# A change to a kernel

A Trainium2 kernel in Tile. Each change is traced through the code before it is run; then its result is given, and at the end why.

## The inputs

From the reference program:

~~~python
D_MODEL = 1024
BATCH = 1
SEQ = 256
DEPTH = 1
CHUNK = 64
P_DIM = 256
SB_HEAD_DIM = 64
SB_WIDTH = 3 * D_MODEL // 8
SB_HEADS = SB_WIDTH // SB_HEAD_DIM
SB_QBLOCK = 128
ML_HEADS = 4
ML_WIDTH = 3 * D_MODEL // 8
ML_HEAD_DIM = ML_WIDTH // ML_HEADS
CONV_K = 4
SGU_WIDTH = D_MODEL - SB_WIDTH - ML_WIDTH
SGU_GROUPS = 4
SGU_GROUP_DIM = SGU_WIDTH // SGU_GROUPS
SGU_BLOCK = 128
IN_SPLITS = (SB_WIDTH, SB_WIDTH, SB_WIDTH, ML_WIDTH, ML_WIDTH, ML_WIDTH, ML_WIDTH, ML_HEADS, ML_HEADS, SGU_WIDTH, SGU_WIDTH)
N_IN = 3 * SB_WIDTH + 4 * ML_WIDTH + 2 * ML_HEADS + 2 * SGU_WIDTH
N_GROUPS = 4
EXPERTS_PER_GROUP = 8
N_EXPERTS = N_GROUPS * EXPERTS_PER_GROUP
TOP_K = 2
D_EXPERT = D_MODEL // 4
MOE_BLOCK = 512
EPS = 1e-6
F32 = jnp.float32
CONV_WIDTH = D_MODEL
CONV_TAPS = 31
DIFF_HEADS = 8
DIFF_HEAD_DIM = 64
DIFF_V_DIM = 2 * DIFF_HEAD_DIM
QK_WIDTH = DIFF_HEADS * 2 * DIFF_HEAD_DIM
ATTN_WIDTH = DIFF_HEADS * DIFF_V_DIM
ROPE_THETA = 500000.0
Q_BLOCK = 128
TOP_K_2 = 8
def setup_inputs(seed=0):
    out = dict(first_inputs(seed))
    for name, value in second_inputs(seed + 1).items():
        if name != "x":
            out[name + "_2"] = value
    return out
def setup_inputs(seed=0):
    import zlib
    import numpy as np
    out = dict(_drawn_inputs(seed))
    spreads = {}
    factors = {'conv_b': 3.664,
     'igate_b': 46.644,
     'sgu_ln_b': 3.869,
     'router_gb': 3.415,
     'router_eb': 2.961,
     'ple_norm_g': 2.904,
     'norm1_g_2': 2.667,
     'conv_dw_b_2': 4.176,
     'conv_ln_g_2': 3.118,
     'conv_ln_b_2': 7.364,
     'b_pw2_2': 5.397,
     'q_norm_g_2': 4.268,
     'k_norm_g_2': 5.502,
     'lambda_q1_2': 124.96,
     'lambda_k1_2': 124.312,
     'lambda_q2_2': 7.469,
     'lambda_k2_2': 4.346,
     'subln_g_2': 2.757}
    for name, (base, spread) in spreads.items():
        noise = np.random.default_rng([zlib.crc32(name.encode()), seed]).standard_normal(out[name].shape)
        drawn = base * np.exp(spread * noise) if base else spread * noise
        out[name] = __import__('jax').numpy.asarray(drawn.astype(out[name].dtype))
    for name, factor in factors.items():
        out[name] = (out[name] * factor).astype(out[name].dtype)
    return out
~~~

## The kernel

This version passes the check below. Parts that the changes do not touch are left out, as marked.

~~~python
from contextlib import ExitStack
import concourse.bass as bass
import concourse.tile as tile
from concourse import mybir
from concourse._compat import with_exitstack
F32 = mybir.dt.float32
F32R = mybir.dt.float32r
BF16 = mybir.dt.bfloat16
I32 = mybir.dt.int32
AF = mybir.ActivationFunctionType
OP = mybir.AluOpType
AX = mybir.AxisListType
# ... lines 13 to 25 left out
D = 1024
EPS = 1e-6
BIG = 1e30
NOT_IN = 512.0
PAD = -1e38
RING = 6
EXTRA = (2, 3, 3)
# ... lines 33 to 38 stand in the diff
MAGIC = 12582912.0
INV_FREQ = [500000.0 ** (-2.0 * j / 16) for j in range(8)]
SHAPES = {
    "p64": [(0, 0, 64, 0), (1, 64, 64, 0)],
    "q32": [(i, 32 * i, 32, 0) for i in range(4)],
# ... lines 44 to 50 left out
def plan(nfix, kinds, ranks):
# ... lines 52 to 54 left out
    for kind in kinds:
# ... lines 56 to 59 left out
        elif kind == "M":
            groups += [(q, "d211")]
            place += [next(ranks["D"])] + [next(ranks["E"]) for _ in range(2)]
        elif kind == "B":
            groups += [(q, "s128")]
            place += [next(ranks["B"])]
        elif kind == "C":
            groups += [(q, "m96")]
            place += [next(ranks["C"]), next(ranks["E"])]
        elif kind == "D":
            groups += [(q, "p64")]
            place += [next(ranks["D"]) for _ in range(2)]
        else:
            groups += [(q, "q32")]
            place += [next(ranks["E"]) for _ in range(4)]
# ... lines 75 to 78 left out
GROUPS1, PLACE1 = plan(NFIX[32], "EDEEEEE", {"D": range(2), "E": range(2, 26)})
GROUPS2, PLACE2 = plan(NFIX[64], "MMDMMCDMAMDCMCDMCDBMCCCE",
                       {"A": [0], "B": [1], "C": range(2, 10), "D": range(10, 29), "E": range(29, 58)})
def tables():
    import numpy as np
    p = np.arange(128)
    cols, where = [], {}
    def put(name, a):
        a = np.asarray(a, np.float32)
        a = np.broadcast_to(a, (128, a.shape[-1])) if a.ndim == 1 else a
        where[name] = (sum(c.shape[1] for c in cols), a.shape[1])
        cols.append(a)
    for sh, segs in SHAPES.items():
# ... lines 92 to 95 left out
        put("t" + sh, t)
        put("m" + sh, m)
    for E, groups, place in ((32, GROUPS1, PLACE1), (64, GROUPS2, PLACE2)):
        e = np.arange(E)
        fixed = e < NFIX[E]
        put(f"place{E}", np.array(place))
        put(f"kmul{E}", np.where(fixed, 0, 64))
        put(f"kadd{E}", np.where(fixed, -1 - e, 63 - e))
        pe = np.minimum(p, E - 1)
        put(f"kmulc{E}", np.where(fixed, 0, 64)[pe][:, None])
        put(f"kaddc{E}", np.where(fixed, -1 - e, 63 - e)[pe][:, None])
        put(f"ecol{E}", pe[:, None])
# ... lines 108 to 113 left out
        put(f"cap{E}", cap)
        put(f"mem{E}", mem)
    return np.ascontiguousarray(np.concatenate(cols, axis=1)), where
MIXED2 = [(nm, j) for names, js in (("qkv", (0,)), ("qkv", (1,)), (("ga",), (0, 1)), ("qkv", (2,)), ("qkv", (3,)),
                                    (("gc",), range(4)), (("ga",), (2, 3))) for j in js for nm in names]
class Stream:
    def __init__(self, nc, pool, n):
        self.nc, self.rings = nc, [(pool, n, [], 1 << 30)]
        self.todo, self.idx = [], {}
        self.tiles, self.issued, self.limit = {}, 0, 1 << 30
        self.freed = set()
    def add(self, key, src, shape):
        self.idx[key] = len(self.todo)
        self.todo.append((key, src, shape))
    def extra(self, pool, n, last):
        self.rings.append((pool, n, [], self.idx[last]))
        self.pump()
    def pump(self):
        while self.issued < min(len(self.todo), self.limit):
# ... lines 133 to 137 left out
            key, src, shape = self.todo[self.issued]
# ... lines 139 to 146 left out
            used.append(self.issued)
            self.issued += 1
    def get(self, key):
        assert self.idx[key] < self.issued, key
        return self.tiles[key]
    def free(self, *keys):
        for k in keys:
            self.tiles.pop(k)
            self.freed.add(self.idx[k])
        self.pump()
# ... lines 157 to 159 left out
def two_blocks(ctx, tc, I, out):
    nc = tc.nc
    V, S, P, PE = nc.vector, nc.scalar, nc.gpsimd, nc.tensor
    def l0(name):
        a = I[name]
        return a[0]
    ring_p = ctx.enter_context(tc.tile_pool(name="ring", bufs=RING, reuse_waits="tile"))
    cst = ctx.enter_context(tc.tile_pool(name="cst", bufs=1, reuse_waits="tile"))
    res = ctx.enter_context(tc.tile_pool(name="res", bufs=1, reuse_waits="tile"))
    sm = ctx.enter_context(tc.tile_pool(name="sm", bufs=3, reuse_waits="tile"))
    gd = ctx.enter_context(tc.tile_pool(name="gd", bufs=1, space=bass.MemoryType.DRAM, reuse_waits="tile"))
    ps_w = ctx.enter_context(tc.tile_pool(name="ps_w", bufs=4, space=PSUM, reuse_waits="tile"))
    ctx.enter_context(tc.manual_schedule())
    def wk(shape, name="wk", dt=F32):
        return ps_w.tile(shape, dt, name=name, tag="wk")
# ... lines 175 to 180 left out
    def fk(shape, name="fk"):
        return banks["f"].tile(shape, F32, name=name, tag="fk")
    def ak(shape, name="ak"):
        return banks["a"].tile(shape, F32, name=name, tag="ak")
    st = Stream(nc, ring_p, RING)
# ... lines 186 to 194 stand in the diff
        st.add(("sq", j), cols(w_in, 256 * j, 256), (8, 256))
    st.add(("va", 0), cols(w_in, 768, 256), (8, 256))
# ... lines 197 to 207 stand in the diff
        st.add(("wo", j), [(0, 3, w_out[:, 0:3, c]), (3, 2, w_out[:, 6:8, c]), (5, 3, w_out[:, 3:6, c])], (8, 256))
    add_ada(1)
    add_ada(2)
    w_gate, w_up, w_down = l0("w_gate"), l0("w_up"), l0("w_down")
    order = {}
    def expert(w, q, eng=mybir.EngineType.SP):
        if q < NFIX[w.shape[0]]:
            return w[q]
        e = nc.values_load(order[w.shape[0]][0:1, q:q + 1], engines=[eng], min_val=0, max_val=w.shape[0] - 1)
        return w[bass.ds(e, 1)].rearrange("a r c -> (a r) c")
# ... lines 218 to 224 left out
    def down_of(name, q, k, f, last):
        if not last:
            return st.get((name, q))[:, k, 512 * f:512 * f + 512]
        return st.get((name, q - q % 4 + 2 * f + q % 4 // 2))[:, 2 * (q % 2) + k]
    keys1 = []
    for q0, sh in GROUPS1:
        if len(keys1) == len(GROUPS1) - 1:
            st.add(("pp", 0), l0("ple_proj_w").rearrange("(k p) c -> p k c", p=128), (2, 1024))
        qs = range(q0, q0 + SHAPES[sh][-1][0] + 1)
        keys1.append([[(n, q) for n in "gu" for q in qs], [("d", q) for q in qs]])
# ... lines 235 to 239 left out
    st.limit = st.idx[("g", NFIX[32])]
    for j in range(4):
        st.add(("pg", j), cols(l0("ple_gate_w"), 256 * j, 256), (8, 256))
    add_ada(3)
    w_in2 = l0("w_in_2")
    for j in range(4):
        st.add(("cb", j), cols(w_in2, 1024 + 256 * j, 256), (8, 256))
        st.add(("ca", j), cols(w_in2, 256 * j, 256), (8, 256))
    for nm, j in MIXED2:
        c0 = {"q": 2048, "k": 3072, "v": 4096, "gc": 5120, "ga": 6144}[nm]
        st.add((nm, j), cols(w_in2, c0 + 256 * j, 256), (8, 256))
    for m in (4, 5):
        add_ada(m)
    for nm, w in (("pw", "w_pw2_2"), ("wo2", "w_out_2")):
        for j in range(4):
            st.add((nm, j), l0(w).rearrange("(k p) c -> p k c", p=128)[:, :, 256 * j:256 * j + 256], (8, 256))
    w_gu, w_dn = l0("w_exp_gu_2"), l0("w_exp_down_2")
    w_sh = {"gu": l0("w_sh_gu_2"), "dn": l0("w_sh_down_2")}
# ... lines 258 to 266 left out
    for q0, sh, *again in GROUPS2:
        qs = range(q0 + len(again), q0 + SHAPES[sh][-1][0] + 1)
        keys2.append([[("gu", q, j) for j in range(2) for q in qs], [("dn", q) for q in qs]])
# ... lines 270 to 274 left out
    for i, g in enumerate(GROUPS2[:-1]):
        if len(GROUPS2[i + 1]) > 2:
            (gu, dn), (gu1, dn1) = keys2[i], keys2[i + 1]
            n, n1 = len(gu) // 2, len(gu1) // 2
            keys2[i], keys2[i + 1] = [[], []], [gu[:n] + gu1[:n1] + gu[n:] + gu1[n1:], dn + dn1]
# ... lines 280 to 285 stand in the diff
    def load(name, shape, src):
        t = cst.tile(shape, F32, name=name)
        P.dma_start(out=t, in_=src)
        return t
    def kcol(name):
        return l0(name).rearrange("(p k) -> p k", k=8)
# ... lines 292 to 294 left out
    t1 = ph.enter_context(tc.tile_pool(name="t1", bufs=2, reuse_waits="tile"))
    split = {}
    split["pool"] = ph.enter_context(tc.tile_pool(name="split1", bufs=AHEAD + 1, reuse_waits="tile"))
    mid_st, early = ph.enter_context(ExitStack()), ph.enter_context(ExitStack())
# ... lines 299 to 304 stand in the diff
    ident = cst.tile([128, 128], F32, name="ident")
    V.tensor_scalar(ident, jp, 0.0, None, op0=OP.is_equal)
    gn1 = load("gn1", [128, 8], kcol("norm1_g"))
# ... lines 308 to 314 stand in the diff
        P.tensor_scalar(t[:, :n], ms, scale, EPS, op0=OP.mult, op1=OP.add)
        P.tensor_tensor(dst, t[:, :n], halfneg[:, :n], op=OP.pow)
    def mean_sq(pool, ms, x, n):
        j = pool.tile([128, D], BF16, name="junk", tag="junk")
        S.activation(j[:, :n], x[:, 0], AF.Square, scale=float(n) ** -0.5, accum_out=ms[:, 0:1])
        j2 = pool.tile([128, D], BF16, name="junk2", tag="junk2")
# ... lines 321 to 331 left out
    def normed(pool, x, name, sq=None, tag="xp", junk=None, r=None):
        if r is None:
            r = inv_rms(pool, x, sq, junk)
        xp = pool.tile([128, 2, 8, 128], F32, name=name, tag=tag, bufs=1)
        for k in (0, 4):
            for tt in range(2):
                src = x[:, tt].rearrange("t (p k) -> t k p", k=8)[:, k:k + 4]
                if tt == 0:
                    V.tensor_scalar(xp[:, tt, k:k + 4], src, r[:, 0:1], None, op0=OP.mult)
                else:
                    S.activation(xp[:, tt, k:k + 4], src, AF.Copy, scale=r[:, 1:2])
        return xp
    def inv_rms(pool, x, sq=None, junk=None):
        ms = sm.tile([128, 2], F32, name="ms")
        if sq is None:
            mean_sq(junk or pool, ms, x, D)
# ... lines 348 to 350 left out
        rsqrt_small(r, ms, 1.0 if sq is None else 1.0 / D, 2)
        return r
    def turned(xp, ks=range(8)):
        for k in ks:
            ps = wk([128, T], "tr")
            for tt in range(2):
                PE.transpose(ps[:, 128 * tt:128 * tt + 128], xp[:, tt, k, :], ident)
            yield k, ps
    def to_T(xp, dst, g, b=None):
        for k, ps in turned(xp):
# ... lines 361 to 372 left out
    def to_parts(xp, x, g=None, ks=range(8)):
        for k, ps in turned(xp, ks):
            if g is None:
                S.activation(x[0][:, k], ps, AF.Copy)
                V.tensor_tensor(x[1][:, k], ps, x[0][:, k].bitcast(F32), op=OP.subtract)
            else:
                S.activation(x[0][:, k], ps, AF.Copy, scale=g[:, k:k + 1])
                V.scalar_tensor_tensor(x[1][:, k], ps, g[:, k:k + 1], x[0][:, k].bitcast(F32),
                                       op0=OP.mult, op1=OP.subtract)
    todo = []
    def fill(n=1):
        for _ in range(min(n, len(todo))):
            for prep, _ in todo[:AHEAD + 1]:
                prep()
            todo.pop(0)[1]()
            tick()
    def ready(n, eng):
        split["eng"] = eng
        for prep, _ in todo[:n]:
# ... lines 392 to 394 left out
    def defer(n, fn):
        later.append([n, fn])
# ... lines 397 to 402 left out
    def settle():
        while later:
            later.pop(0)[1]()
    def piece(prep, run):
        state = []
        def once():
            if not state:
                state.append(prep())
        todo.append((once, lambda: run(state[0])))
    def parts(w, free=None):
# ... lines 413 to 416 left out
        split.get("eng", V).tensor_tensor(lo, w, hi.bitcast(F32), op=OP.subtract)
        if free:
            st.free(free)
        return hi, lo
    def dense(key, evac, mms, bank=fk):
        ps = []
        def run(w, i):
            if i == 0:
                ps.append(bank([128, 2, 256]))
            mms(ps[0], w, i)
            if i == 1:
                evac(ps[0])
        return [(lambda i=i: parts(st.get(key)[:, 4 * i:4 * i + 4], key if i == 1 else None), lambda w, i=i: run(w, i))
                for i in range(2)]
    def queue(*pieces):
        for p in pieces:
            piece(*p)
    def crossed(a, b, *rest):
        return [a[0], b[0], a[1], b[1]] + [p for r in rest for p in r]
    def dense_tok(x, key, n, evac, bank=fk):
        def mms(ps, w, i):
            for tt in range(2):
                for k in range(4):
                    xs = [x[j][:, 4 * i + k, 128 * tt:128 * tt + 128] for j in range(2)]
                    for m, (a, b) in enumerate(((0, 0), (1, 0), (0, 1))):
                        PE.matmul(ps[:, tt, :n], lhsT=xs[a], rhs=w[b][:, k], skip_group_check=True,
                                  start=(i + tt + k + m == 0), stop=(i == 1 and k == 3 and m == 2))
        return dense(key, lambda ps: evac(ps[:, :, :n]), mms, bank)
    def dense_feat(x, key, m, nb, evac):
        def mms(ps, w, i):
            for b in range(nb):
                for k in range(4):
                    for z, (a, c) in enumerate(((0, 0), (0, 1), (1, 0))):
                        PE.matmul(ps[:m, b], lhsT=w[a][:, k, m * b:m * b + m], rhs=x[c][:, 4 * i + k],
# ... lines 451 to 459 stand in the diff
    wsl = e1.tile([128, 4, 128], F32, name="wsl")
    P.dma_start(out=wsl, in_=l0("sgu_w").rearrange("g t s -> t g s"))
    bsl = e1.tile([4, 128], F32, name="bsl")
    P.dma_start(out=bsl, in_=l0("sgu_b"))
    ifb = a1.tile([8, 1], F32, name="ifb")
    P.dma_start(out=ifb[0:4], in_=l0("igate_b").rearrange("(p k) -> p k", k=1))
    P.dma_start(out=ifb[4:8], in_=l0("fgate_b").rearrange("(p k) -> p k", k=1))
    where = tables()[1]
    tab = [cst.tile(list(I["tables"].shape), F32, name="tab")]
    P.dma_start(out=tab[0], in_=I["tables"])
    def iotas(pool):
        tab[1:] = [pool.tile([128, T], F32, name="iot"), pool.tile([128, 64], F32, name="iot0")]
        P.iota(tab[1], pattern=[[1, T]], base=0, channel_multiplier=0, allow_small_or_imprecise_dtypes=True)
        P.iota(tab[2], pattern=[[1, 64]], base=-int(NOT_IN), channel_multiplier=0, allow_small_or_imprecise_dtypes=True)
# ... lines 474 to 480 left out
    gcat = cst.tile([128, 8], F32, name="gcat")
    for k, n, nm in ((0, 3, "sb_out_g"), (3, 2, "sgu_out_g"), (5, 3, "mnorm_g")):
        P.dma_start(out=gcat[:, k:k + n], in_=l0(nm).rearrange("(k p) -> p k", p=128))
    P.tensor_scalar(gcat[:, 5:8], gcat[:, 5:8], 0.5, None, op0=OP.mult)
    gn2 = load("gn2", [128, 8], kcol("norm2_g"))
    gple = load("gple", [128, 8], kcol("ple_norm_g"))
    gn1b = load("gn1b", [128, 8], kcol("norm1_g_2"))
    gn2b = load("gn2b", [128, 8], kcol("norm2_g_2"))
    bada = load("bada", [128, 6, 8], l0("b_ada_2").rearrange("(m p k) -> p m k", p=128, k=8))
    rw1 = cst.tile([128, 8, 64], F32, name="rw1", tag="rw")
    P.memset(rw1, 0.0)
    P.dma_start(out=rw1[:, :, 0:4], in_=l0("router_gw").rearrange("(p k) c -> p k c", k=8))
    P.dma_start(out=rw1[:, :, 12:44], in_=l0("router_ew").rearrange("(p k) c -> p k c", k=8))
    rb1 = cst.tile([128, 44], F32, name="rb1")
    P.memset(rb1[:, 4:12], PAD)
    P.dma_start(out=rb1[:, 0:4], in_=bcast_rows(l0("router_gb")))
    P.dma_start(out=rb1[:, 12:44], in_=bcast_rows(l0("router_eb")))
# ... lines 498 to 504 left out
    guv = e1.tile([128, 2, 2, 256], F32, name="guv")
    cin = e1.tile([96, 8, 3 + T], F32, name="cin")
# ... lines 507 to 517 left out
    def put_va(ps):
        S.activation(vaT, ps[:, 0], AF.Copy)
        defer(1, turn_va)
# ... lines 521 to 525 left out
    def put_vo(j, ps):
# ... lines 527 to 529 left out
        elif j == 1:
# ... lines 531 to 535 left out
    def gates(w):
        ps = wk([8, T], "if")
        for k in range(8):
            for m, (a, b) in enumerate(((0, 0), (0, 1), (1, 0))):
                PE.matmul(ps, lhsT=w[a][:, k], rhs=xs[b][:, k], start=(k + m == 0), stop=(k == 7 and m == 2))
        V.tensor_scalar(zrow, ps, ifb, None, op0=OP.add)
        defer(1, turn_gates)
    def turn_gates():
        ps = wk([128, 2, 8], "if")
# ... lines 545 to 551 left out
        V.tensor_tensor(lo, wif, hi.bitcast(F32), op=OP.subtract)
        return hi, lo
    def put_cv(j, ps):
        S.activation(cin[:, 2 * j:2 * j + 2, 3:], ps, AF.Copy)
        for i in (2 * j, 2 * j + 1):
            V.tensor_scalar(cacc[:, i], cin[:, i, 3:], cvT[:, i, 3:4], cvT[:, i, 4:5], op0=OP.mult, op1=OP.add)
        for tap in range(3):
            for i in (2 * j, 2 * j + 1):
                V.scalar_tensor_tensor(cacc[:, i], cin[:, i, tap:tap + T], cvT[:, i, tap:tap + 1],
# ... lines 561 to 566 stand in the diff
        queue(*dense_feat(xs, ("sq", j), 128, 2, lambda ps, j=j: put_sq(j, ps)))
    queue(*dense_tok(xs, ("va", 0), 256, lambda ps: V.tensor_copy(va[:, :, 0:256], ps)))
    queue(*dense_feat(xs, ("va", 1), 128, 1, put_va))
# ... lines 570 to 581 stand in the diff
    V.tensor_scalar(negge, jp, 0.0, -BIG, op0=OP.is_le, op1=OP.mult)
    neggt = cst.tile([128, 128], BF16, name="neggt")
    V.tensor_scalar(neggt, jp, 0.0, -BIG, op0=OP.is_lt, op1=OP.mult)
    neglt = cst.tile([128, 128], BF16, name="neglt")
    V.tensor_scalar(neglt, jp, 0.0, -BIG, op0=OP.is_gt, op1=OP.mult)
    mlt = cst.tile([128, 128], F32, name="mlt")
    V.tensor_scalar(mlt, jp, 0.0, None, op0=OP.is_gt)
    onesb = cst.tile([128, 128], BF16, name="onesb")
    V.memset(onesb, 1.0)
    zerob = cst.tile([128, 128], BF16, name="zerob")
    V.memset(zerob, 0.0)
    rank_in = cst.tile([128, T], BF16, name="rank_in")
    V.memset(rank_in[:, 128:T], 1.0)
    V.scalar_tensor_tensor(rank_in[:, 0:128], ident, -NOT_IN, mlt, op0=OP.mult, op1=OP.add)
    twice = cst.tile([128, 64], F32, name="twice")
    V.tensor_tensor(twice, ident[:, 0:64], ident[:, 64:128], op=OP.add)
    nge = cst.tile([128, 128], F32, name="nge")
    V.tensor_scalar(nge, jp, 0.0, -1.0, op0=OP.is_le, op1=OP.mult)
    nle = cst.tile([128, 128], F32, name="nle")
    V.tensor_scalar(nle, jp, 0.0, -1.0, op0=OP.is_ge, op1=OP.mult)
    nones = cst.tile([128, 128], F32, name="nones")
    V.memset(nones, -1.0)
    fill(8)
    wsT = e1.tile([128, 4, 128], F32, name="wsT")
    ps = wk([128, 4, 128], "ws")
# ... lines 607 to 610 left out
    ps = wk([128, 4], "bs")
    PE.transpose(ps, bsl, ident[0:4, 0:4])
    bsT = e1.tile([128, 4], F32, name="bsT")
    V.tensor_copy(bsT, ps)
    fill(2)
    yp = a1.tile([128, 2, 8, 128], F32, name="yp", tag="xp")
# ... lines 617 to 621 left out
    def sgu_a():
        mu = e1.tile([128, 8], F32, name="mu")
        V.tensor_reduce(mu, vg, axis=AX.X, op=OP.add)
        V.tensor_scalar(mu, mu, -1.0 / 64, None, op0=OP.mult)
        V.tensor_tensor(vg, vg, mu[:, :, None].to_broadcast([128, 8, 64]), op=OP.add)
        vsq = e1.tile([128, 8, 64], F32, name="vsq", tag="junk2")
        S.activation(vsq, vg, AF.Square)
        vv = a1.tile([128, 8], F32, name="vv")
        V.tensor_reduce(vv, vsq, axis=AX.X, op=OP.add)
        vr = e1.tile([128, 8], F32, name="vr")
        rsqrt_small(vr, vv, 1.0 / 64, 8)
        sg["vr"] = vr
    def sgu_b():
        V.tensor_tensor(vg, vg, sg["vr"][:, :, None].to_broadcast([128, 8, 64]), op=OP.mult)
        P.tensor_tensor(vt, vt, sgul[:, 0:1].to_broadcast([128, 2, 256]), op=OP.mult)
        P.tensor_tensor(vt, vt, sgul[:, 1:2].to_broadcast([128, 2, 256]), op=OP.add)
    def sgu_c():
# ... lines 639 to 641 left out
        yc = e1.tile([128, 4, 2, 64], F32, name="yc", tag="wsl")
        V.tensor_tensor(yc, px, bsT[:, :, None, None].to_broadcast([128, 4, 2, 64]), op=OP.add)
        yct = e1.tile([128, 2, 4, 64], F32, name="yct")
# ... lines 645 to 647 left out
        mean_sq(e1, ms, yct.rearrange("p t g c -> p t (g c)"), 256)
# ... lines 649 to 658 left out
        S.activation(lt, lt, AF.Exp, scale=-1.0)
        S.activation(lt, lt, AF.Ln, bias=1.0)
        V.scalar_tensor_tensor(lf, zf, 0.0, lt, op0=OP.min, op1=OP.subtract)
# ... lines 662 to 685 left out
        V.tensor_tensor(nm, nFs, negM, op=OP.add)
# ... lines 687 to 697 left out
    pya = [ak([128, 384], "pya") for _ in range(2)]
    sb = {}
    def sb_a(hd):
# ... lines 701 to 708 left out
        S.activation(e, e, AF.Exp, scale=-1.0)
        S.activation(e, e, AF.Ln, bias=1.0)
        sp = t1.tile([128, 3, 128], F32, name="sb_sp", bufs=3)
        V.scalar_tensor_tensor(sp, z, 0.0, e, op0=OP.max, op1=OP.add)
        V.tensor_tensor(sp[:, 0::2], sp[:, 0::2], mlt[:, None, :].to_broadcast([128, 2, 128]), op=OP.mult)
# ... lines 714 to 716 left out
        PE.matmul(z, lhsT=nge, rhs=sp, start=False, stop=False, skip_group_check=True)
# ... lines 718 to 722 left out
        sb[hd] = a
    def sb_c(hd):
        a = sb.pop(hd)
        v0, v1 = va[:, 0, 64 * hd:64 * hd + 64], va[:, 1, 64 * hd:64 * hd + 64]
        PE.matmul(pya[0][:, 64 * hd:64 * hd + 64], lhsT=a[:, 0], rhs=v0, start=True, stop=True)
# ... lines 728 to 770 stand in the diff
        pw = wk([128, 3, 128], "pw")
        sel = ident[0:4, hd:hd + 1].to_broadcast([4, 128])
        PE.matmul(pw[:, 0:2], lhsT=sel, rhs=gt["negM"], start=True, stop=False, skip_group_check=True)
        PE.matmul(pw[:, 2], lhsT=sel, rhs=gt["negM"][:, 128:256], start=False, stop=False, skip_group_check=True)
        PE.matmul(pw[:, 0], lhsT=identb, rhs=neggt, start=False, stop=False, skip_group_check=True)
        PE.matmul(pw[:, 2], lhsT=identb, rhs=neggt, start=False, stop=True, skip_group_check=True)
# ... lines 777 to 781 left out
        S.activation(wd[:, 0:2], pw[:, 0:2], AF.Exp, bias=gt["gcol"][:, 0, hd:hd + 1])
        S.activation(wd[:, 2], pw[:, 2], AF.Exp, bias=gt["gcol"][:, 1, hd:hd + 1])
# ... lines 784 to 786 left out
    def ml_b(hd):
        sw = mm.pop(hd)
        if not pn:
            pn.extend(ak([128, 4, 97], "pn") for _ in range(2))
# ... lines 791 to 794 left out
    wo = [dense_tok(ys, ("wo", j), 256, lambda ps, j=j: put_wo(j, ps), bank=fk if j < 2 else ak) for j in range(4)]
# ... lines 796 to 799 left out
    def put_ya():
        ms = sm.tile([128, 2], F32, name="ms")
        j1 = m1.tile([128, D], BF16, name="junk", tag="junk")
        for tt in range(2):
            S.activation(j1[:, :384], pya[tt], AF.Square, scale=384.0 ** -0.5, accum_out=ms[:, tt:tt + 1])
        r = sm.tile([128, 2], F32, name="rstd")
        rsqrt_small(r, ms, 1.0, 2)
# ... lines 807 to 813 stand in the diff
                fill()
        S.preload_act_table_set("natural_log_exp_and_others")
    def next_ring(old, name, n, stack, last):
        old.close()
        pool = tc.tile_pool(name=name, bufs=n, side="right", reuse_waits="tile")
        st.extra(stack.enter_context(pool), n, last)
    fill(2)
    sgu_a()
    fill(1)
# ... lines 823 to 831 stand in the diff
        if i == 6:
            S.preload_act_table_set("exp_and_others")
            S.activation(osig, osig, AF.Tanh, scale=0.5)
        if 6 <= i:
            ml_a(i - 6)
        fill()
        if 0 <= i - 8:
            ml_b(i - 8)
        if 0 <= i - 1 < 6:
            sb_b(i - 1)
        if i < 9:
            fill()
        if 0 <= i - 2 < 6:
            sb_c(i - 2)
        if i in also:
            also[i]()
        if i == 7:
            put_ya()
            next_ring(mid_st, "ring1c", EXTRA[2], last_ring, ("d", 25))
        if i == 8:
            queue(*[w[0] for w in wo])
    ml_b(2)
    ml_b(3)
    to_parts(yp, ys, gcat, range(5))
    hb = [t1.tile([128, 4, 96], F32, name="hb", tag="sb_e") for _ in range(2)]
    hsq = [t1.tile([128, 4, 96], F32, name="hsq", tag="sb_sp", bufs=3) for _ in range(2)]
# ... lines 858 to 863 left out
    for tt in range(2):
        V.tensor_tensor(hb[tt], pn[tt][:, :, 0:96], den[:, tt, :, None].to_broadcast([128, 4, 96]), op=OP.mult)
        S.activation(hsq[tt], hb[tt], AF.Square)
    fill(len(todo) - 2)
# ... lines 868 to 871 left out
    for tt in range(2):
        V.tensor_tensor(hb[tt], hb[tt], hr[:, tt, :, None].to_broadcast([128, 4, 96]), op=OP.mult)
        V.scalar_tensor_tensor(mixed(tt, 5, 3), osig[:, tt], 1.0, hb[tt].rearrange("t g c -> t (g c)"),
                               op0=OP.add, op1=OP.mult)
    fill(2)
    ada2 = ada(2, wk)
    queue(*ada2[:2])
    to_parts(yp, ys, gcat, range(5, 8))
    queue(*[w[1] for w in wo])
    queue(*ada2[2:])
    fill(len(todo) - 2)
    next_ring(ph, "ring1d", 1, last_ring, ("d", 25))
    dp.close()
    def tok_parts(xp, hi, lo):
        P.tensor_copy(hi[:, 1], xp[:, 1])
        P.tensor_tensor(lo[:, 1], xp[:, 1], hi[:, 1].bitcast(F32), op=OP.subtract)
        S.activation(hi[:, 0], xp[:, 0], AF.Copy)
        V.tensor_tensor(lo[:, 0], xp[:, 0], hi[:, 0].bitcast(F32), op=OP.subtract)
    def start_y(y):
        for tt in range(2):
            for f in range(2):
                PE.matmul(y[tt][f], lhsT=zerob, rhs=onesb[:, None, :].to_broadcast([128, 4, 128]), start=True, stop=False,
                          skip_group_check=True)
    def router(pool, xT, w):
        ps = wk([128, T], "rt")
# ... lines 897 to 922 left out
        ps = wk([128, 2, 64], "pos")
# ... lines 924 to 931 left out
    def sorted_experts(k, tp, E, ng, pos_e, posT_e, selb, W_e, limit):
# ... lines 933 to 963 left out
        st.limit = limit
# ... lines 965 to 983 left out
        pw = wk([128, 512], "wq")
        for tt in range(2):
            PE.transpose(pw[0:E, 128 * tt:128 * tt + 128], W_e[:, tt], ident)
        WT = tp.tile([E, T], F32, name="WT", tag="hh", bufs=1)
        V.tensor_copy(WT, pw[0:E, 0:256])
        yield r
        pw = wk([128, 512], "wq")
        for tt in range(2):
            PE.matmul(pw[:, E * tt:E * tt + E], lhsT=WT[:, 128 * tt:128 * tt + 128], rhs=perm, start=True, stop=True)
        W = k.tile([128, 2, E], F32, name="Wq")
        V.tensor_copy(W, pw[:, 0:2 * E].rearrange("p (a b) -> p a b", a=2))
        r.update(pos=pos, posT=posT, cnt=cnt, flag=flag, W=W)
        yield r
    def moe(E, k_pool, tp, groups, xhi, xlo, pos_e, posT_e, selb, W_e, gc, bc, y, gate_of, up_of, gu_of, down_of, keys,
# ... lines 998 to 1013 left out
        def dispatch(s):
            d = tp.tile([128, 2, 256], F32R, name="disp")
            for j in range(2):
                for qi, off, w, base in SG[2 * s + j]:
                    q = groups[2 * s + j][0] + qi
                    V.tensor_tensor(d[:, :, 128 * j + off:128 * j + off + w],
                                    (iot if s else tab[2])[:, None, base:base + w].to_broadcast([128, 2, w]),
                                    (so["pos"] if s else pos_e)[:, :, q:q + 1].to_broadcast([128, 2, w]), op=OP.is_equal)
# ... lines 1022 to 1034 left out
        def dispT(g):
# ... lines 1036 to 1039 left out
            for qi, off, w, base in SG[g]:
                PE.matmul(ps[off:off + w, 0:256], lhsT=identb[:E, q0 + qi:q0 + qi + 1].to_broadcast([E, w]),
# ... lines 1042 to 1053 left out
        def gate_up(g, between=lambda: None):
# ... lines 1055 to 1057 left out
            if gu_of:
                for k in range(8):
# ... lines 1060 to 1063 left out
                    if k == 3:
                        st.free(*keys(g)[0][:len(keys(g)[0]) // 2])
            else:
                for part, of in ((0, gate_of), (1, up_of)):
# ... lines 1068 to 1073 left out
                    if part == 0:
                        st.free(*keys(g)[0][:len(keys(g)[0]) // 2])
            GU[g] = ps
        def act(g):
            ps = GU.pop(g)
            sg = tp.tile([128, 256], F32, name="sg", bufs=1)
            S.activation(sg, ps[:, 0:256], AF.Silu)
# ... lines 1081 to 1085 left out
        def trans(g):
            hh = GU.pop(g)
# ... lines 1088 to 1119 left out
        def spill(e, base, room):
# ... lines 1121 to 1125 left out
            V.scalar_tensor_tensor(d, so["pos"][:, :, e:e + 1].to_broadcast([128, 2, 64]), -float(base),
                                   iot[:, None, 0:64].to_broadcast([128, 2, 64]), op0=OP.add, op1=OP.is_equal)
# ... lines 1128 to 1132 left out
            PE.matmul(pd[:, 0:256], lhsT=identb[:E, e:e + 1].to_broadcast([E, 128]), rhs=so["posT"], start=True, stop=True)
# ... lines 1134 to 1136 left out
            V.tensor_tensor(xg, ps, gc[:, :, None].to_broadcast([128, 8, 64]), op=OP.mult)
            if bc is not None:
                V.tensor_tensor(xg, xg, bc[:, :, None].to_broadcast([128, 8, 64]), op=OP.add)
# ... lines 1140 to 1148 left out
            S.activation(sg[64:128], pu[0:64, 0:256], AF.Silu)
# ... lines 1150 to 1198 left out
        for g in range(NG):
# ... lines 1200 to 1209 left out
            st.free(*keys(g)[0][len(keys(g)[0]) // 2:])
# ... lines 1211 to 1222 left out
            st.free(*keys(g)[1])
# ... lines 1224 to 1238 left out
        P.dma_start(out=t, in_=src)
        return t
    def load_pre():
        pre["rw2"] = cst.tile([128, 8, 64], F32, name="rw2", tag="rw")
        P.dma_start(out=pre["rw2"], in_=l0("w_router_2").rearrange("(p k) c -> p k c", k=8))
        stage = pr.tile([128, D], F32, name="stage", tag="finalg")
        pre["pin"] = stage[:, 0:512].rearrange("t (a c) -> t a c", a=2)
        P.dma_start(out=pre["pin"], in_=I["p"][0, 0].rearrange("(a t) c -> t a c", a=2))
        crow = pr.tile([34, D], F32, name="crow", tag="pT")
        P.dma_start(out=crow[0:31], in_=l0("conv_dw_2"))
# ... lines 1249 to 1253 left out
        for i, nm in enumerate(("q_norm_g_2", "k_norm_g_2")):
            P.dma_start(out=pre["qkg"][:, i], in_=bcast_rows(l0(nm)[0:16]))
            for m in range(2):
                P.dma_start(out=pre["gturn"][64 * m:64 * m + 64, i:i + 1], in_=l0(nm).rearrange("(p k) -> p k", k=1))
        pre["sub"] = prload("sub", [128, 128], bcast_rows(l0("subln_g_2")))
        pre["lam4"] = stage[:, 512:768].rearrange("t (a c) -> t a c", a=4)
        for i, nm in enumerate(("lambda_q1_2", "lambda_k1_2", "lambda_q2_2", "lambda_k2_2")):
            P.dma_start(out=pre["lam4"][:, i], in_=bcast_rows(l0(nm)))
        pre["posi"] = pr.tile([128, 2], I32, name="posi")
        P.dma_start(out=pre["posi"], in_=l0("positions_2").rearrange("(a t) -> t a", a=2))
    def pre_a():
        dwT = pr.tile([128, 8, 34], F32, name="dwT")
        ps = wk([128, 8, 34], "dw")
# ... lines 1267 to 1270 left out
        ps = wk([128, 2, T], "tr")
# ... lines 1272 to 1288 left out
    def pre_b():
# ... lines 1290 to 1307 left out
        for which in range(2):
            for i, (t, g) in enumerate(((1, 0), (0, 1), (1, 1), (0, 0))):
                V.tensor_tensor(rope[:, which, i], scs[:, t],
                                pre["qkg"][:, which, None, 8 * g:8 * g + 8].to_broadcast([128, 2, 8]), op=OP.mult)
# ... lines 1312 to 1314 left out
        pre["finalg"] = pr.tile([128, D], F32, name="finalg", tag="finalg")
        P.dma_start(out=pre["finalg"], in_=bcast_rows(I["final_g"]))
# ... lines 1317 to 1323 left out
    tp = ph.enter_context(tc.tile_pool(name="moe1_t", bufs=2, reuse_waits="tile"))
# ... lines 1325 to 1332 left out
    xp = normed(tp, h, "xp2", hsum, "xg0")
# ... lines 1334 to 1336 left out
    to_T(xp, xT2, gn2)
    tok_parts(xp, xhi, xlo)
    ps = router(tp, xT2, rw1)
    fill(1)
    lg = b1.tile([128, 2, 44], F32, name="lg")
    V.tensor_tensor(lg, ps[:, :, :44], rb1[:, None, :].to_broadcast([128, 2, 44]), op=OP.add)
# ... lines 1343 to 1345 left out
    V.tensor_tensor(ge, lg[:, :, 0:4], gm[:, :, 0:1].to_broadcast([128, 2, 4]), op=OP.subtract)
    S.activation(ge, ge, AF.Exp)
    for tt in range(2):
        V.tensor_tensor(ev[:, tt, 0:32].rearrange("p (g e) -> p g e", g=4),
                        lg[:, tt, 12:44].rearrange("p (g e) -> p g e", g=4),
                        gpen[:, tt, :, None].to_broadcast([128, 4, 8]), op=OP.add)
# ... lines 1352 to 1355 left out
    V.tensor_tensor(W1, ev[:, :, 0:32], em[:, :, 0:1].to_broadcast([128, 2, 32]), op=OP.subtract)
    S.activation(W1, W1, AF.Exp)
    def weights1():
        fill(1)
        put_posT()
        V.tensor_tensor(W1, W1, selb, op=OP.mult)
# ... lines 1362 to 1365 left out
        V.tensor_tensor(W1, W1, gw[:, :, 0:1].to_broadcast([128, 2, 32]), op=OP.mult)
# ... lines 1367 to 1370 left out
    def open_proj():
        last_ring.close()
        pp = pp_st.enter_context(tc.tile_pool(name="pp", bufs=1, side="right", reuse_waits="tile"))
        pps.append(pp.tile([128, 2, D], F32, name="pps"))
    def proj(*js):
        pss = {}
        for j in js:
            ps = pss[j] = wk([128, 2, 256], "pp")
            for tt in range(2):
                for k in range(2):
                    PE.matmul(ps[:, tt], lhsT=pre["pT"][:, k, 128 * tt:128 * tt + 128],
                              rhs=st.get(("pp", 0))[:, k, 256 * j:256 * j + 256], start=(k == 0), stop=(k == 1))
        def put():
            for j, ps in pss.items():
                S.activation(pps[0][:, :, 256 * j:256 * j + 256], ps, AF.Copy)
        return put
# ... lines 1387 to 1390 left out
        P.dma_start(out=w, in_=expert(w_down, q, mybir.EngineType.Pool)
                    .rearrange("(p k) c -> p k c", k=2)[:, k, 512 * f:512 * f + 512])
# ... lines 1393 to 1398 left out
    moe(32, k1, tp, GROUPS1, xhi, xlo, pos, posT, selb, W1, gn2, None, y,
        lambda e, k: st.get(("g", e))[:, k], lambda e, k: st.get(("u", e))[:, k], None,
# ... lines 1401 to 1404 left out
    st.free(("pp", 0))
# ... lines 1406 to 1408 left out
    b2 = ple.enter_context(tc.tile_pool(name="b2", bufs=1, reuse_waits="tile"))
    t2 = ple.enter_context(tc.tile_pool(name="t2", bufs=2, reuse_waits="tile"))
    xs = halves(b2, "x3")
    sums = b2.tile([128, 2, 2, 4], F32, name="sums")
    def put_pg(j, ps):
# ... lines 1414 to 1420 left out
        (V if j == 3 else P).tensor_tensor(h[:, :, c], sg, pre["finalg"][:, None, c].to_broadcast([128, 2, 256]), op=OP.mult)
# ... lines 1422 to 1432 left out
        else:
            defer(1, squares)
    queue(*crossed(*(dense_tok(xs, ("pg", j), 256, lambda ps, j=j: put_pg(j, ps)) for j in range(4))))
    queue(*ada(3, fk))
    taps = {V: [], P: []}
    def conv_some(eng, n):
        q = taps[eng]
        for _ in range(n):
            if not q:
                return
            i, tap = q[0].pop(0)
# ... lines 1444 to 1454 left out
        for _ in range(n):
# ... lines 1456 to 1477 left out
    xp = normed(b2, h, "xp3", r=r)
# ... lines 1479 to 1484 left out
    V.tensor_reduce(ssum, sums, axis=AX.X, op=OP.add)
# ... lines 1486 to 1496 left out
    a2 = ph.enter_context(tc.tile_pool(name="a2", bufs=1, reuse_waits="tile"))
    t2 = ph.enter_context(tc.tile_pool(name="t2b", bufs=2, reuse_waits="tile"))
    dwT, rope, gturn, sub, nlam = (pre[n] for n in ("dwT", "rope", "gturn", "sub", "nlam"))
    xs = halves(a2, "x4")
    x4.extend(xs)
    acc = a2.tile([128, 8, T], F32, name="acc")
    xp = normed(a2, h, "xp4", r=r4)
    fill(2)
    for k, ps in turned(xp):
# ... lines 1506 to 1517 left out
    P.dma_start(out=bpw, in_=bcast_rows(l0("b_pw2_2")))
# ... lines 1519 to 1527 left out
        S.activation(sq, pv, AF.Square, scale=0.125)
        ss = sm.tile([128, 8], F32, name="ss8")
        V.tensor_reduce(ss, sq, axis=AX.X, op=OP.add)
        P.tensor_scalar(ss, ss, EPS, None, op0=OP.add)
        rr = sm.tile([128, 8], F32, name="rr8")
        P.tensor_tensor(rr, ss, half8, op=OP.pow)
# ... lines 1534 to 1571 left out
    at = {}
# ... lines 1573 to 1582 left out
        at[hd] = psc
# ... lines 1584 to 1590 left out
        at[hd] = psc, mx
# ... lines 1592 to 1600 left out
        at[hd] = ex, sm2
# ... lines 1602 to 1605 left out
        tiles = ((0, slice(0, 1)), (1, slice(1, 3)))
# ... lines 1607 to 1611 left out
        at[hd] = ex
# ... lines 1613 to 1616 left out
        at[hd] = paT
# ... lines 1618 to 1621 left out
        at[hd] = aT
# ... lines 1623 to 1650 left out
        P.tensor_tensor(s, x(0), x(1), op=OP.add)
# ... lines 1652 to 1691 left out
        for ks in (range(4), range(4, 8)):
# ... lines 1693 to 1719 left out
    after = {}
# ... lines 1721 to 1730 left out
        step(1, 0, 0, P if n in WHEN["pool"] else V)
# ... lines 1732 to 1737 left out
    P.dma_start(out=ln["g1b"], in_=gb[2].to_broadcast([128, D]))
# ... lines 1739 to 1747 left out
    st.extra(ph.enter_context(tc.tile_pool(name="ring2", bufs=EXTRA2, reuse_waits="tile")), EXTRA2, ("dn", 63))
    k2 = ph.enter_context(tc.tile_pool(name="k2", bufs=1, reuse_waits="tile"))
    tp = ph.enter_context(tc.tile_pool(name="moe2_t", bufs=2, reuse_waits="tile"))
# ... lines 1751 to 1764 left out
    xp = normed(tp, h, "xp5", hsum, "xg0")
# ... lines 1766 to 1770 left out
    ps = router(tp, xT, pre["rw2"])
# ... lines 1772 to 1804 left out
    gr, _ = top_of(gv, gt8, 8, 4)
# ... lines 1806 to 1810 left out
    er, _ = top_of(ev, et, 64, 8)
# ... lines 1812 to 1817 left out
        V.tensor_tensor(W2, selb, sc, op=OP.mult)
        V.tensor_reduce(wsum[:, :, 0], W2, axis=AX.X, op=OP.add)
        V.reciprocal(wsum, wsum)
        V.tensor_scalar(wsum, wsum, 2.5, None, op0=OP.mult)
        V.tensor_tensor(W2, W2, wsum.to_broadcast([128, 2, 64]), op=OP.mult)
# ... lines 1823 to 1825 left out
        P.dma_start(out=w.rearrange("p a b -> p (a b)"),
                    in_=expert(w_gu, q, mybir.EngineType.Pool).rearrange("(p k) c -> p k c", k=8)[:, k])
    def again_down2(w, q, k, f):
        P.dma_start(out=w, in_=expert(w_dn, q, mybir.EngineType.Pool).rearrange("(p k) c -> p k c", k=2)[:, k, 512 * f:512 * f + 512])
# ... lines 1830 to 1846 left out
def kernel(**inputs):
# ... lines 1848 to 1860 left out
    for i, (shape, dtype) in enumerate(_OUTS):
        dt = _mybir.dt.from_np(_np.dtype(dtype))
        outs.append(nc.dram_tensor(f"out_{i}_dram", shape, dt, kind="ExternalOutput").ap())
# ... lines 1864 to 1868 left out
~~~

## The check

Each version is built for the chip and then run in the instruction-level simulator with its race detector on. The run must end, and the outputs must be finite and agree with the reference within bounds. A version can fail by a data race, a semaphore race, a deadlock, NaN or inf, wrong values, a read of memory that it has not written, or a refusal by the build. The simulator fills memory that was never written with NaN and refuses most reads of bytes that still belong to an earlier tile. Tile gives a tile its slot at its first write; tiles of one tag take their slots in the order in which the code first writes them, while other ready work may be reordered; a deadlock over slots is found when the kernel is built.

## Change 1, to the kernel above

~~~diff
--- before.py
+++ after.py
@@ -33,6 +33,7 @@
 EXTRA2 = 10
 AHEAD = 2
 ON_POOL = (0, 3, 6)
+WARM = 20
 TWO_PI = 6.283185307179586
 TWO_PI_PARTS = (6.28125, 0.0019340515136718750, 1.2556659146e-06)
 PI_IN = 3.1415925
@@ -186,9 +187,14 @@
     ring_st, last_ring, pp_st = (ctx.enter_context(ExitStack()) for _ in range(3))
     def cols(w, c0, n, k=8):
         return w.rearrange("(p k) c -> p k c", k=k)[:, :, c0:c0 + n]
-    w_in = l0("w_in")
+    w_in, w_ada = l0("w_in"), l0("w_ada_2")
+    def add_ada(m, ks=range(4)):
+        for i in ks:
+            st.add(("ad", m, i), cols(w_ada, D * m, D)[:, 2 * i:2 * i + 2], (2, D))
+    add_ada(0, (0, 1))
     for j in range(4):
         st.add(("cv", j), cols(w_in, 1152 + 192 * j, 192), (8, 192))
+        add_ada(0, {0: (2,), 1: (3,)}.get(j, ()))
     for j in range(2):
         st.add(("uv", j), cols(w_in, 2696 + 256 * j, 256), (8, 256))
     for j in range(3):
@@ -197,11 +203,6 @@
     st.add(("va", 1), cols(w_in, 1024, 128), (8, 128))
     for j in range(3):
         st.add(("vo", j), cols(w_in, 1920 + 256 * j, 256), (8, 256))
-    w_ada = l0("w_ada_2")
-    def add_ada(m):
-        for i in range(4):
-            st.add(("ad", m, i), cols(w_ada, D * m, D)[:, 2 * i:2 * i + 2], (2, D))
-    add_ada(0)
     w_out = l0("w_out").rearrange("(k p) c -> p k c", p=128)
     for j in range(4):
         c = slice(256 * j, 256 * j + 256)
@@ -280,6 +281,8 @@
     limit2 = st.idx[("gu", NFIX[64], 0)]
     h = res.tile([128, 2, D], F32, name="h")
     hsum = res.tile([128, 2, 4], F32, name="hsum")
+    cact = cst.tile([128, 8], F32, name="c_in")
+    nc.sync.dma_start(out=cact, in_=l0("c_2").rearrange("(p k) -> p k", k=8))
     for tt in range(2):
         nc.sync.dma_start(out=h[:, tt], in_=l0("x")[128 * tt:128 * tt + 128, :])
     st.extra(ring_st.enter_context(tc.tile_pool(name="ring1", bufs=EXTRA[0], side="right", reuse_waits="tile")), EXTRA[0], ("ad", 3, 3))
@@ -299,6 +302,8 @@
     m1 = mid_st.enter_context(tc.tile_pool(name="m1", bufs=1, reuse_waits="tile"))
     e1 = early.enter_context(tc.tile_pool(name="e1", bufs=1, reuse_waits="tile"))
     jp = cst.tile([128, 256], I32, name="jp", tag="mrow0")[:, 0:128]
+    warm = e1.tile([128, 512], BF16, name="warm")
+    V.memset(warm, 0.0)
     P.iota(jp, pattern=[[1, 128]], base=0, channel_multiplier=-1)
     halfneg = cst.tile([128, 8], F32, name="halfneg")
     P.memset(halfneg, -0.5)
@@ -308,7 +313,6 @@
     lrows = e1.tile([5, 768], F32, name="lrows")
     P.dma_start(out=lrows[0:4], in_=l0("conv_w"))
     P.dma_start(out=lrows[4:5], in_=I["conv_b"])
-    cact = load("c_in", [128, 8], kcol("c_2"))
     wif = load("wif", [128, 8, 8], cols(w_in, 2688, 8))
     def rsqrt_small(dst, ms, scale, n):
         t = sm.tile([128, 8], F32, name="rs_t")
@@ -451,9 +455,54 @@
                                   skip_group_check=True, start=(i + b + k + z == 0),
                                   stop=(i == 1 and k == 3 and z == 2))
         return dense(key, lambda ps: evac(ps[:m, :nb]), mms)
+    mod = cst.tile([128, 6, 8], F32, name="mod")
+    a1c = cst.tile([128, 8], F32, name="a1c")
+    a2c = cst.tile([128, 8], F32, name="a2c")
+    gb = {}
+    def ada(m, bank):
+        ps = []
+        def run(i):
+            if i == 0:
+                ps.append(bank([128, 512], "ad"))
+            for n in range(2):
+                k = 2 * i + n
+                for j in range(4):
+                    PE.matmul(ps[0][32 * j:32 * j + 32, :256], lhsT=cact[:, k:k + 1].to_broadcast([128, 32]),
+                              rhs=st.get(("ad", m, i))[:, n, 256 * j:256 * j + 256], start=(k == 0), stop=(k == 7))
+            st.free(("ad", m, i))
+            if i < 3:
+                return
+            defer(0, put)
+        def put():
+            row = cst.tile([128, 256], F32, name=f"mrow{m}", tag=f"mrow{m % 2}")
+            V.tensor_copy(row, ps[0][:, :256])
+            P.dma_start(out=mod[:, m], in_=row[0:128:32].rearrange("a (p k) -> a p k", k=8))
+            defer(5, finish)
+        def finish():
+            P.tensor_tensor(mod[:, m], mod[:, m], bada[:, m], op=OP.add)
+            if m == 1:
+                P.tensor_scalar(a1c, mod[:, 1], 1.0, None, op0=OP.add)
+                P.tensor_tensor(a1c, a1c, gn1b, op=OP.mult)
+            elif m == 4:
+                P.tensor_scalar(a2c, mod[:, 4], 1.0, None, op0=OP.add)
+                P.tensor_tensor(a2c, a2c, gn2b, op=OP.mult)
+            elif m in (2, 5):
+                if m == 2:
+                    P.tensor_scalar(mod[:, m], mod[:, m], 0.5, None, op0=OP.mult)
+                gb[m] = gd.tile([1, D], F32, name=f"gd{m}")
+                P.dma_start(out=gb[m].rearrange("a (p k) -> (a p) k", k=8), in_=mod[:, m])
+        return [(lambda: None, lambda _, i=i: run(i)) for i in range(4)]
     xs = halves(a1, "x1")
+    pw = ak([128, 512], "warm")
+    for _ in range(WARM):
+        PE.matmul(pw, lhsT=warm[:, 0:128], rhs=warm, start=True, stop=True)
+    S.activation(cact, cact, AF.Silu)
+    ada0 = ada(0, ak)
+    ada0[0][1](None)
     xp = normed(a1, h, "xp1", junk=e1)
-    to_parts(xp, xs, gn1)
+    to_parts(xp, xs, gn1, range(4))
+    ada0[1][1](None)
+    to_parts(xp, xs, gn1, range(4, 8))
     sgul = e1.tile([128, 2, 256], F32, name="sgul")
     P.dma_start(out=sgul[:, 0], in_=bcast_rows(l0("sgu_ln_g")))
     P.dma_start(out=sgul[:, 1], in_=bcast_rows(l0("sgu_ln_b")))
@@ -561,6 +610,9 @@
                                        cacc[:, i], op0=OP.mult, op1=OP.add)
     for j in range(4):
         queue(*dense_feat(xs, ("cv", j), 96, 2, lambda ps, j=j: put_cv(j, ps)))
+    for n, p in ((1, ada0[2]), (3, ada0[3])):
+        piece(*p)
+        todo.insert(n, todo.pop())
     for j in range(2):
         queue(*dense_tok(xs, ("uv", j), 256, lambda ps, j=j: S.activation(guv[:, j], ps, AF.Gelu_apprx_tanh)))
     for j in range(3):
@@ -570,12 +622,12 @@
     piece(gate_parts, gates)
     for j in range(3):
         queue(*dense_tok(xs, ("vo", j), 256, lambda ps, j=j: put_vo(j, ps)))
-    fill(1)
+    fill(2)
     ps = wk([128, 8, 5], "cw")
     for j in range(8):
         PE.transpose(ps[:96, j, :], lrows[0:5, 96 * j:96 * j + 96], ident[0:5, 0:5])
     V.tensor_copy(cvT, ps[:96])
-    fill(1)
+    fill(2)
     identb = cst.tile([128, 128], BF16, name="identb")
     V.tensor_copy(identb, ident)
     negge = cst.tile([128, 128], BF16, name="negge")
@@ -728,43 +780,6 @@
         PE.matmul(pya[1][:, 64 * hd:64 * hd + 64], lhsT=a[:, 1], rhs=v0, start=True, stop=False)
         PE.matmul(pya[1][:, 64 * hd:64 * hd + 64], lhsT=a[:, 2], rhs=v1, start=False, stop=True)
     rb2 = load("rb2", [128, 64], bcast_rows(l0("router_bias_2")))
-    mod = cst.tile([128, 6, 8], F32, name="mod")
-    a1c = cst.tile([128, 8], F32, name="a1c")
-    a2c = cst.tile([128, 8], F32, name="a2c")
-    gb = {}
-    def ada(m, bank):
-        ps = []
-        def run(i):
-            if i == 0:
-                ps.append(bank([128, 512], "ad"))
-            for n in range(2):
-                k = 2 * i + n
-                for j in range(4):
-                    PE.matmul(ps[0][32 * j:32 * j + 32, :256], lhsT=cact[:, k:k + 1].to_broadcast([128, 32]),
-                              rhs=st.get(("ad", m, i))[:, n, 256 * j:256 * j + 256], start=(k == 0), stop=(k == 7))
-            st.free(("ad", m, i))
-            if i < 3:
-                return
-            defer(0, put)
-        def put():
-            row = cst.tile([128, 256], F32, name=f"mrow{m}", tag=f"mrow{m % 2}")
-            V.tensor_copy(row, ps[0][:, :256])
-            P.dma_start(out=mod[:, m], in_=row[0:128:32].rearrange("a (p k) -> a p k", k=8))
-            defer(5, finish)
-        def finish():
-            P.tensor_tensor(mod[:, m], mod[:, m], bada[:, m], op=OP.add)
-            if m == 1:
-                P.tensor_scalar(a1c, mod[:, 1], 1.0, None, op0=OP.add)
-                P.tensor_tensor(a1c, a1c, gn1b, op=OP.mult)
-            elif m == 4:
-                P.tensor_scalar(a2c, mod[:, 4], 1.0, None, op0=OP.add)
-                P.tensor_tensor(a2c, a2c, gn2b, op=OP.mult)
-            elif m in (2, 5):
-                if m == 2:
-                    P.tensor_scalar(mod[:, m], mod[:, m], 0.5, None, op0=OP.mult)
-                gb[m] = gd.tile([1, D], F32, name=f"gd{m}")
-                P.dma_start(out=gb[m].rearrange("a (p k) -> (a p) k", k=8), in_=mod[:, m])
-        return [(lambda: None, lambda _, i=i: run(i)) for i in range(4)]
     qkb, pn = cacc, []
     mm = {}
     def ml_a(hd):
@@ -807,7 +822,6 @@
         for tt in range(2):
             V.tensor_scalar(mixed(tt, 0, 3), pya[tt], r[:, tt:tt + 1], None, op0=OP.mult)
     def silu():
-        S.activation(cact, cact, AF.Silu)
         for j in range(4):
             S.activation(qkb[:, 2 * j:2 * j + 2], cacc[:, 2 * j:2 * j + 2], AF.Silu)
             if j % 2:
@@ -823,9 +837,9 @@
     silu()
     sgu_b()
     fill(1)
-    queue(*ada(0, fk))
-    queue(*ada(1, wk))
+    queue(*ada(1, fk))
     also = {0: sgu_c, 1: lambda: next_ring(early, "ring1b", EXTRA[1], ring_st, ("ad", 3, 3)), 3: gate_a, 4: gate_b, 5: gate_c}
+    print('TODO',len(todo))
     for i in range(10):
         if i < 6:
             sb_a(i)
~~~

### Trace

**Step 1, hunks in order.**
- Constants: `WARM = 20`.
- Stream: `w_ada` and `add_ada` move up and gain `ks`. The order becomes ad00, ad01, cv0, ad02, cv1, ad03, cv2, cv3, uv... The old `add_ada(0)` after the `vo` loads goes.
- `cact` becomes a `cst` tile filled by `nc.sync.dma_start` ahead of the `h` loads.
- `warm`, `e1`, [128, 512] BF16, is zeroed on V.
- The old `load("c_in", ...)` goes.
- `mod`, `a1c`, `a2c`, `gb` and `ada` move up. Twenty warm matmuls go into an `ak` bank, the Silu of `cact` moves here, and `ada0[0]` and `ada0[1]` run directly. `to_parts` is split into k 0..3 and 4..7.
- `ada0[2]` and `ada0[3]` enter `todo` at positions 1 and 3.
- `fill(1)` becomes `fill(2)`, twice, around `cvT`.
- The old definitions and the old Silu go. `queue(*ada(0, fk))` goes, `ada(1)` takes `fk`, and a print is added.

**Step 2, stream slots.** Are the keys issued when `get` is called? `RING` is 6 and `EXTRA[0]` is 2, so 8 slots cover ad00, ad01, cv0, ad02, cv1, ad03, cv2 and cv3. `ada0[0][1](None)` gets ad00 and frees it, then ad01 follows. Shapes (2, 1024) and (8, 256) both hold 2048 elements. Consumption follows the stream order closely: cv0a, ad02, cv0b, ad03. Key `("ad", 3, 3)` still exists when `st.extra` names it. Part of `pump` is left out, but the eight slots answer the first gets.

**Step 3, new operands.** `warm` is written by `V.memset` before the PE reads it as a 128-column lhsT and a 512-column rhs, and 512 fp32 outputs fill one bank. Each warm matmul is `start=True`, and nobody reads `pw`. `cact` is written by the sync DMA, then Silu on S, then read by PE; Tile tracks all three on the tile. Matmuls of `ada` write partitions 32j..32j+31 for j = 0..3, one quadrant each. By the PSUM page of the Trainium skill, a `first_mm` clears bits per bank × written quadrant, so the four `start=(k == 0)` clears do not touch each other. Step k = 7 is in `ada0[3]`, after k = 0..6.

**Step 4, the `ak` bank.** The helper's pool size is left out. The warm tile is last touched before `ada0` opens its tile, so even one slot would serve. `pya` is taken by `ak` long after the evacuation of `ada0`. No fault shows here.

**Step 5, names read by the deferred functions.** `finish` for m = 0 reads `bada`. That name is assigned before the queues are filled, and `finish` is deferred by 5 after `put`, so both name and write precede the read. `defer` and `later` are in scope. `kcol` of `c_2` gives the same view as the inline `rearrange`.

**Step 6, order of `todo`.** The four `dense_feat` calls give cv0a, cv0b, cv1a, cv1b, ... The first insertion at 1 gives cv0a, ad2, cv0b. The second at 3 gives cv0a, ad2, cv0b, ad3, cv1a. First `fill(2)`: cv0a, ad2. Then `V.tensor_copy(cvT, ps[:96])`. Second `fill(2)`: cv0b, ad3. `put_cv(0)`, which reads `cvT`, runs in cv0b, after the copy. That order is sound, as before.

**Step 7, when does `put` of m = 0 run?** In ad3, i = 3, so `defer(0, put)` is called. `fill` reads `todo.pop(0)[1]()` and then `tick()`. The body of `tick` is left out; a delay of 0, beside delays of 1 and 5 elsewhere, is the smallest there is, so the natural reading is that it is due at that same tick. The second `fill(2)` would therefore end with `put` already traced.

**Step 8, which slot does `put` take?** It makes `row = cst.tile([128, 256], F32, name=f"mrow{m}", tag=f"mrow{m % 2}")`, that is tag `mrow0` for m = 0. Pool `cst` has `bufs=1`. The tag already has a holder: `jp = cst.tile([128, 256], I32, name="jp", tag="mrow0")[:, 0:128]`. So `V.tensor_copy(row, ps[0][:, :256])`, the first write of `row`, needs the slot of `jp`.

**Step 9, is `jp` dead by then?** `ident` reads it early. After the second `fill(2)` come `V.tensor_scalar(negge, jp, ...)`, then `neggt`, `neglt`, `mlt`, `nge` and `nle`, all reading `jp`. Before the change `ada(0, fk)` was queued after `silu()` and `sgu_b()`, far past `nle`. Now six reads of `jp` are traced after the write that wants its slot.

**Step 10, what follows.** The release of `jp` depends on all its accessors, the last being `nle` on V. The copy into `row` is also on V and comes earlier. The context is under `tc.manual_schedule()`, which by its name keeps the written order. The copy waits for the release; the release waits for `nle`; `nle` stands behind the copy on the Vector queue, strict FIFO by the PSUM page of the Trainium skill. That is a cycle. A second engine does not help, since both ends are on V.

**Step 11, could something open the cycle?** If `tick` fired a zero delay only one piece later, `put` would land in `fill(8)`, after `nle`, and the slot would be free. Reordering of V work would also avoid it. The printed lines show neither.

**Step 12, remaining places.** `mrow1` belongs to m = 1, 3 and 5, and `jp` never holds it. Moving `ada(1)` from `wk` to `fk` puts its one bank where `ada(0)` had its own. The split `to_parts` covers k 0..7 once, and `turned` regenerates PSUM tiles per k. The print only writes text at build time.

**Step 13, weighing.** One fault stands: the early `put` of m = 0 claims tag `mrow0` while `jp` still has six readers to come on the same engine. It is certain if a zero delay is due at the next `tick` and written order is kept. The forecast is a slot deadlock, found while the kernel is built.

Verdict before the run: it deadlocks (chance of passing: 10 in 100).

### Result

The version deadlocked.

~~~text
DeadlockException: Deadlock detected!
Tile mrow0_393 (needed by I-394, InstTensorCopy from kernel.py::478) is waiting for a slot of tag 'mrow0' (without tag= or offset=, a tile's tag is its name) of pool 'cst' (bufs=1); all of that tag's slots are held by jp_120.
Tile whi_518 (needed by I-520, InstActivation from kernel.py::420) is waiting for a slot of tag 'whi' (without tag= or offset=, a tile's tag is its name) of pool 'split1' (bufs=3); all of that tag's slots are held by whi_421, whi_450, whi_489.
Tile w_454 (needed by I-455, InstDMACopy from kernel.py::146) is waiting for a slot of tag 'w' (without tag= or offset=, a tile's tag is its name) of pool 'ring' (bufs=6); all of that tag's slots are held by w_293, w_328, w_381, w_391, w_95, w_97.
If the tiles on a line above must be live at the same time, raise bufs= for their tag or give some of them another tag.
  line 1878, in kernel: with _tile.TileContext(nc) as tc:
~~~

## Trying a fix

Steps 8 to 10 found this: mrow0_393 of I-394, the copy at line 478, waits for jp_120; whi_518 and w_454 are likely stuck behind it. A repair can keep m = 0 off `mrow0`. Swapping parity adds no space and needs no later `put`.

~~~diff
--- before.py
+++ after.py
@@ -475,5 +475,5 @@
             defer(0, put)
         def put():
-            row = cst.tile([128, 256], F32, name=f"mrow{m}", tag=f"mrow{m % 2}")
+            row = cst.tile([128, 256], F32, name=f"mrow{m}", tag=f"mrow{(m + 1) % 2}")
             V.tensor_copy(row, ps[0][:, :256])
             P.dma_start(out=mod[:, m], in_=row[0:128:32].rearrange("a (p k) -> a p k", k=8))
~~~

The row of m = 0 now takes `mrow1`, which no printed tile holds at that point. The first row on `mrow0` is that of m = 1, queued after `sgu_b()`, where all printed reads of `jp` are past. Both tags keep their size, so no space is added. The risks are a left-out tile that holds `mrow1`, or a second fault behind this deadlock; both look less likely than a pass. Chance of passing: 77 in 100.

The patched version read memory that it had not written, or went out of bounds.

~~~text
RuntimeError: Attempt to read data for sbuf tensor y1hi_765 (id: 115) accessed memory that's potentially conflicting with
  - x1hi_138 (line 376, id: 27)
~~~

### A second try, on top of the first

The first fault is gone: the build passes, and a fault that it hid shows. The message says that a read of y1hi_765 meets bytes still belonging to x1hi_138; `ys` likely lies there. By the printed lines, 31 pieces less 20 filled leave 11 before the loop; `ada(1)` makes 15. Before the change 29 less 18, plus 8, made 19. The loop asks for 19 fills: two at i = 0 to 8, one at i = 9. Removing `queue(*ada(0, fk))` thus empties `todo` at i = 7. The pieces `w[0]`, queued at i = 8, are next, so the fill of i = 9 runs wo 0 before `to_parts(yp, ys, gcat, range(5))` writes `ys`. A repair can queue them after that fill; i = 9 does so without padding.

~~~diff
--- before.py
+++ after.py
@@ -863,5 +863,5 @@
             put_ya()
             next_ring(mid_st, "ring1c", EXTRA[2], last_ring, ("d", 25))
-        if i == 8:
+        if i == 9:
             queue(*[w[0] for w in wo])
     ml_b(2)
~~~

At i = 9 the queueing line stands after the only fill of that turn, and `to_parts` for k 0..4 precedes the next printed fill. All four `w[0]` pieces remain, so `fill(len(todo) - 2)` again runs two of them on `fk` banks, and the two on `ak` follow the reads of `pn`. The risks are a left-out fill that upsets the counts, and deferred work that gets fewer ticks in the loop. A pass is likelier. Chance of passing: 80 in 100.

The patched version passed the check.

The run confirms that both faults are gone from the check; the patched version was not run on a chip. The second patch cures the early read: wo 0 now comes after `to_parts`. That `ys` lies in the reused bytes, and that no left-out line fills, were guesses. It gives up the filler piece at i = 9, and its early weight split. By the printed counts, lowering the bound of `if i < 9:` to 5 would also keep a piece of `ada(1)` for the fill of i = 9; a bound of 6 to 8 would not. The parity swap was not run alone to the end.

## Why change 1 failed

A tile gets its slot at its first write, and a `bufs=1` tag must be released first; this comes from the message and the stated slot behaviour. What protected the lines before the change was the late queueing of `ada(0, fk)`: its row was first written past the last read of `jp`.

The second fault has its own rule. A count of `fill()` calls orders nothing by itself: a piece runs when its turn comes, and the reader of a tile must be queued so that its turn falls after the write. Tile orders accesses as the code traces them, so a read traced before the write gets no wait for it. Before the change the queue held just enough pieces for the loop, and the last fill took one of `ada(1, wk)`. By the printed counts, the only protection was that the queue did not run out before that fill.

On a chip. The build stops while the instructions are being ordered, so no program exists and nothing reaches a chip.

The trace in hindsight. The forecast of a deadlock was right. Steps 8 to 10 decided it and hold. Step 7 rested on the left-out body of `tick`, and step 10 read `manual_schedule()` by its name; the message fits both readings and leaves no room for the escapes of step 11. Steps 2 and 4 relied on the left-out parts of `pump` and of the bank pools; the patched version keeps the early pieces and the `ak` bank, and passed. Step 13 counted one fault, but there were two: step 6 followed the queue only to the second `fill(2)`, and nobody compared the pieces left with the fills of the loop.

To carry over. When work is moved earlier in a manually scheduled kernel, look up the tag of every tile it allocates, including tags built from an index, and check that no remaining reader of the earlier holder of a `bufs=1` slot stands behind the new tile's first write, on the same engine or through a chain of waits over other engines. Then recount the queue it left: fewer pieces before a fixed number of fills pull later pieces forward, perhaps ahead of the write of their input.
